# A change to a kernel

A Trainium2 kernel in raw Bass. Each change is traced through the code before it is run; then its result is given, and at the end why.

## The inputs

From the reference program:

~~~python
D_MODEL = 1024
BATCH = 1
SEQ = 512
DEPTH = 2
RMS_EPS = 1e-6
ROPE_THETA = 500000.0
HEAD_DIM = 64
ROPE_DIMS = HEAD_DIM // 4
Q_BLOCK = 128
NEG_INF = -1e30
MLSTM_HEADS = 4
MLSTM_HEAD_DIM = D_MODEL // 2 // MLSTM_HEADS
MLSTM_W = MLSTM_HEADS * MLSTM_HEAD_DIM
MLSTM_CHUNK = 64
CONV_WIDTH = 4
DIFF_HEADS = 4
DIFF_HEAD_DIM = D_MODEL // 2 // DIFF_HEADS // 2
DIFF_W = DIFF_HEADS * 2 * DIFF_HEAD_DIM
NSA_HEADS = D_MODEL // HEAD_DIM
NSA_KV_HEADS = 4
NSA_HEAD_DIM = HEAD_DIM
NSA_Q_W = NSA_HEADS * NSA_HEAD_DIM
NSA_KV_W = NSA_KV_HEADS * NSA_HEAD_DIM
CMP_BLOCK = 32
CMP_STRIDE = 16
CMP_HIDDEN = 256
SEL_BLOCK = 64
N_SEL = 6
N_LOCAL = 2
WINDOW = 256
NSA_Q_BLOCK = 32
FORCE_SCORE = 1e4
FFN_HIDDEN = -(-8 * D_MODEL // (3 * 256)) * 256
EVEN_SPLITS = (2 * MLSTM_W, MLSTM_W, MLSTM_W, MLSTM_HEADS, MLSTM_HEADS, DIFF_W, DIFF_W, DIFF_W)
ODD_SPLITS = (NSA_Q_W,) + (NSA_KV_W,) * 6 + (3 * NSA_HEADS,)
kernel_name = "hybrid_mlstm_diffattn_nsa_swiglu"
~~~

The reference program's inputs, by name, type and shape:

~~~text
x: float32 [1, 512, 1024]
l0_mix_norm: float32 [1024]
l0_w_in: float32 [1024, 3592]
l0_conv_w: float32 [4, 1024]
l0_b_igate: float32 [4]
l0_b_fgate: float32 [4]
l0_mlstm_norm: float32 [4, 128]
l0_lam_q1: float32 [64]
l0_lam_k1: float32 [64]
l0_lam_q2: float32 [64]
l0_lam_k2: float32 [64]
l0_diff_norm: float32 [4, 128]
l0_w_out: float32 [1024, 1024]
l0_ffn_norm: float32 [1024]
l0_w_gate: float32 [1024, 2816]
l0_w_up: float32 [1024, 2816]
l0_w_down: float32 [2816, 1024]
l1_mix_norm: float32 [1024]
l1_w_in: float32 [1024, 2608]
l1_cmp_pos_k: float32 [32, 64]
l1_cmp_w1_k: float32 [2048, 256]
l1_cmp_w2_k: float32 [256, 64]
l1_cmp_pos_v: float32 [32, 64]
l1_cmp_w1_v: float32 [2048, 256]
l1_cmp_w2_v: float32 [256, 64]
l1_b_gate: float32 [16, 3]
l1_w_out: float32 [1024, 1024]
l1_ffn_norm: float32 [1024]
l1_w_gate: float32 [1024, 2816]
l1_w_up: float32 [1024, 2816]
l1_w_down: float32 [2816, 1024]
final_norm: float32 [1024]
~~~

## The kernel

This version passes the check below. Parts that the changes do not touch are left out, as marked.

~~~python
from contextlib import ExitStack
import concourse.bass as bass
from concourse import mybir
ALU = mybir.AluOpType
ACT = mybir.ActivationFunctionType
AX = mybir.AxisListType
F32 = mybir.dt.float32
F32R = mybir.dt.float32r
P = 128
D = 1024
T = 512
KT = D // P
TT = T // P
# ... lines 14 to 16 left out
EPS = 1e-6
# ... lines 18 to 23 left out
LAM_INIT = 0.2
UNIT = HALF * P
VMW = 4 * (P + 1)
# ... lines 27 to 29 left out
C_CONV, C_MLN, C_DFN, C_POSK, C_POSV, PROWS = 40, 72, 76, 80, 96, 112
GAIN = [0, 8, 16, 24, 32]
K_IDENT, K_ONES, K_ROPEC, K_ROPES, K_CAUSAL, K_WIN = 0, 128, 256, 768, 1280, 1792
K_CADD, K_VIS, K_TRI, K_SEL, K_KLT, K_SA, K_SB, K_HALF, K_END = 2176, 2304, 2336, 2464, 2976, 3040, 3048, 3056, 3088
def shape_constants():
# ... lines 35 to 47 left out
    col = np.arange(P)
    c[:, K_CAUSAL + T - P:K_CAUSAL + T] = np.where(col[None, :] <= r[:, None], 0.0, -BIG)
# ... lines 50 to 52 left out
    for i in range(TT):
# ... lines 54 to 57 left out
    c[:, K_TRI:K_TRI + P] = r[:, None] <= col[None, :]
# ... lines 59 to 79 left out
AT = {unit: u for u, unit in enumerate(UNIT_LIST)}
FIRST = {name: AT[name, 0] for name, _ in UNIT_LIST}
WIDTH = {"IF": KT * 8, "GT": KT * 48, "DN0": UNIT, "DN1": UNIT}
def stage_of(u):
    return UNIT_LIST[u]
def loads_of(u):
# ... lines 86 to 92 stand in the diff
         + [("KC", 0), ("KC", 1), ("VC", 0), ("VC", 1), ("KS", 0), ("KS", 1), ("KW", 0), ("KW", 1)]
         + [("Q", m) for m in range(5)] + [("KCD", 0), ("Q", 5), ("Q", 6), ("Q", 7), ("GT", 0)]
         + [("VSW", i) for i in range(4)]
         + [("OC", k) for k in range(8)] + [("OB", k) for k in range(16)]
# ... lines 97 to 104 stand in the diff
        if kind in ("DN0", "DN1"):
            b, nxt = k % 2, 2
        elif kind in ("UP0", "UP1"):
            b, nxt = k % ABANKS, 0
        elif kind == "IF":
# ... lines 110 to 112 left out
        elif kind in ("QD", "KD", "QK", "O"):
# ... lines 114 to 124 left out
NSETS = TT * 2 * HEADS
# ... lines 126 to 146 left out
def tile_at(m, it=0, step=2):
    return slice(m * T, (m + 1) * T) if isinstance(it, int) else bass.ds(it * (step * T) + m * T, T)
def trunk(nc, A, consts, out):
    with ExitStack() as ctx:
# ... lines 151 to 157 left out
        def S(name):
            if name not in sems:
                sems[name] = ctx.enter_context(nc.semaphore(name))
            return sems[name]
        kc = place("shape_constants", K_END)
        par = place("feature_params", PROWS)
# ... lines 164 to 171 left out
        tmp = [place(f"work{s}", 516) for s in range(4)]
# ... lines 173 to 188 left out
        nmx = place("neg_max", 16)
        rsum = place("row_sum", 16)
# ... lines 191 to 196 left out
        def row(name, first, rows, dt=F32):
            return place(name, rows * T, dt, arena + 4 * first * T)
        qk = row("qk_m", 0, 8)
        vm = place("v_m", 4 * VMW, F32, arena + 4 * 8 * T)
        so = row("sig_o", 13, 4)
        qd = row("q_d", 17, 4)
# ... lines 203 to 208 stand in the diff
        osq = place("head_squares", P, F32, arena + 4 * (43 * T + 2 * P))
        mixh = [row("mix_high_m", 4, 4, F32R), row("mix_high_d", 21, 4, F32R)]
        mixl = [row("mix_low_m", 0, 4, F32R), row("mix_low_d", 17, 4, F32R)]
        xnat = row("x_rows", 29, 8)
        grow = row("gate_rows", 29, 8)
        prow = row("param_rows", 37, 1)
        lamv = row("lam_vectors", 38, 1)
        xsq = row("x_squares", 39, 2)
        ipre, fpre = row("i_pre", 41, 1)[0:4, :], row("f_pre", 42, 1)[0:4, :]
        Gh = row("ffn_high", 0, HT, F32R)
        Gl = row("ffn_low", HT, HT, F32R)
        qraw = row("q_raw", 0, 8)
        gpre = row("gate_pre", 31, 1)[0:48, :]
        selm = row("sel_mask", 0, 4)
        tk = row("topk_work", 4, 2)
        qrot = row("q_rot", 8, 8)
        ksd = row("k_sel_dup", 16, 4)
        kwd = row("k_win_dup", 20, 4)
        vsw = row("v_sel_win", 24, 4)
        oacc = row("o_rows", 28, 8)
        kvd = [row("k_cmp_dup", 28, 4), row("v_cmp_dup", 32, 4)]
        kph = row("cmp_in_high", 36, 4, F32R)
        kpl = row("cmp_in_low", 40, 4, F32R)
        sr = [row(f"score{s}", 36 + s if s < 3 else 6, 1) for s in range(4)]
        eT = [row(f"probs_T{s}", 39 + s if s < 3 else 7, 1) for s in range(4)]
        vcb = row("vc_blocks", 42, 2)
        vhid = [row(f"v_hidden{s}", 28 + s, 1) for s in range(2)]
        cT = [row(f"cmp_probs_T{i}", 36 + i, 1) for i in range(TT)]
        hrow = row("hidden_rows", 30, 1)
        hg = place("h_gained", KT * T, F32, y_at)
        orow = place("out_rows", KT * T, F32, y_at + 4 * KT * T)
        abank = [ctx.enter_context(nc.psum_tensor(f"acc{b}", [P, T], F32)) for b in range(ABANKS)]
        aux = ctx.enter_context(nc.psum_tensor("aux", [P, 4, T], F32))
        ident = kc[:, K_IDENT:K_IDENT + P]
        ones = kc[:, K_ONES:K_ONES + P]
        ropec, ropes = kc[:, K_ROPEC:K_ROPEC + T], kc[:, K_ROPES:K_ROPES + T]
        FIN = [[abank[2], abank[3]], [aux[:, 2, :], aux[:, 3, :]], [abank[1], aux[:, 1, :]], [abank[2], abank[3]]]
        TR = abank[2][:, 0:P]
        OUT = [abank[3][:, :], aux[:, 2, :]]
        def num(k):
            return (qk if k < 4 else qd)[:, (k % 4) * T:(k % 4 + 1) * T]
        def step(n):
            return (n // 16, n % 16 // 4, n % 4)
        def v_dst(name, i):
            if name == "VD":
                return vd[:, tcol(i)].rearrange("p (h n) -> p h n", n=P)
            return vm[:, i * VMW:(i + 1) * VMW].rearrange("p (h n) -> p h n", n=P + 1)[:, :, 0:P]
# ... lines 256 to 263 left out
        def ps(tile):
            b = BANK[tile][0]
            return abank[b] if b < ABANKS else aux[:, b - ABANKS, :]
        def col(m, n=P):
            return slice(m * n, (m + 1) * n)
        def tcol(m):
            return slice(m * T, (m + 1) * T)
        def bank_free(tile):
            return S(f"bank_free{BANK[tile][0]}")
        def wait_bank(eng, tile, it=0, per=0):
            n = BANK[tile][1]
            if n:
                eng.wait_ge(bank_free(tile), n + it * per)
        def wait_taken(eng, tile, it=0, per=0):
            eng.wait_ge(bank_free(tile), BANK[tile][1] + 1 + it * per)
# ... lines 279 to 325 left out
        def _(sp):
            sp.dma_start(kc[:, 0:256], consts[:, 0:256]).then_inc(S("ident_in"), 16)
# ... lines 328 to 368 left out
            sp.dma_start(kc[:, 256:K_END], consts[:, 256:K_END]).then_inc(S("consts_in"), 16)
# ... lines 370 to 379 left out
            sp.wait_ge(S("out_done"), 16 * TT)
        @block.tensor
        def _(pe):
# ... lines 383 to 388 left out
            def feature_unit(u, tile, y_ready=None, it=0, per=0, uses=0, mid=None):
# ... lines 390 to 392 left out
                for k in range(KT):
                    if y_ready:
                        pe.wait_ge(S(y_ready[0]), y_ready[1] + k)
                    mm = mm3(ps(tile)[:, :], wh[s][:, col(k)], wl[s][:, col(k)], yh[:, tcol(k)], yl[:, tcol(k)],
# ... lines 397 to 400 left out
            def token_unit(u, tiles, j, fresh=False):
                s = u % SPL
                unit_split(u)
                for i, tile in enumerate(tiles):
                    if j == 0:
                        wait_bank(pe, tile)
                    for kk in range(2):
# ... lines 408 to 411 left out
                        mm = mm3(ps(tile)[:, :], yh[:, y], yl[:, y], wh[s][:, tcol(kk)], wl[s][:, tcol(kk)],
                                 k == 0, k == KT - 1)
                mm.then_inc(S("unit_done"), 1)
            def narrow_unit(u, tile, n):
# ... lines 416 to 418 left out
                for k in range(KT):
                    mm = mm3(ps(tile)[0:n, :], wh[s][:, k * n:(k + 1) * n], wl[s][:, k * n:(k + 1) * n],
                             yh[:, tcol(k)], yl[:, tcol(k)], k == 0, k == KT - 1)
                mm.then_inc(S("unit_done"), 1)
            def norm_columns(n):
                pe.wait_ge(S("sq_sum"), 9 * n)
                for i in range(TT):
                    mm = pe.matmul(aux[:, 0, 2 * i:2 * i + 2], tmp[0][:, col(i)], ones[:, 0:2], start=True, stop=True)
                mm.then_inc(S("norm_cols"), 1)
            def norm_rows(n):
                pe.wait_ge(S("norm_diag"), n + 1)
                pe.matmul(aux[:, 1, :], ones, tmp[3][:, 0:T], start=True, stop=True).then_inc(S("norm_rows"), 1)
# ... lines 431 to 441 stand in the diff
                for q in range(4):
# ... lines 443 to 448 stand in the diff
                    norm_rows(0)
            narrow_unit(AT["IF", 0], ("IF", 0), 64)
            for j in range(4):
                token_unit(AT["VM", j], [("VM", i) for i in range(4)], j)
                if j == 2:
                    pe.wait_ge(S("gate_rows"), 7)
                    pe.wait_ge(S("consts_in"), 16)
                    for i in range(TT):
                        pe.transpose(aux[:, 0, 4 * i:4 * i + 4], grow[0:4, 3 * T + i * P:3 * T + (i + 1) * P],
                                     ident[0:4, 0:4])
                        mm = pe.transpose(aux[:, 0, 16 + 4 * i:20 + 4 * i],
                                          grow[0:4, 5 * T + i * P:5 * T + (i + 1) * P], ident[0:4, 0:4])
                    mm.then_inc(S("gate_cols"), 1)
                    for h in range(3):
                        pe.matmul(aux[:, 1 + h, :], kc[0:4, K_SEL + h * P:K_SEL + (h + 1) * P],
# ... lines 464 to 466 left out
            pe.matmul(aux[:, 0, :], kc[0:4, K_SEL + 3 * P:K_SEL + 4 * P],
                      grow[0:4, 6 * T:7 * T], start=True, stop=True).then_inc(S("negM_rows"), 1)
            def scores(n):
                m, h, i = step(n)
                if m == 0:
# ... lines 472 to 475 left out
                    else:
                        pe.wait_ge(S("d_max"), 2 * n)
# ... lines 478 to 481 left out
                else:
                    if i == 0:
                        pe.wait_ge(S("qk_done"), 2 * h + 2)
                    if n < 18:
                        pe.wait_ge(S("d_max"), 32)
                    else:
                        pe.wait_ge(S("m_weight"), n - 17)
                    for s in range(i + 1):
                        mm = pe.matmul(aux[:, n % 2, col(s)], qk[:, (4 + h) * T + s * P:(4 + h) * T + (s + 1) * P],
                                       qk[:, h * T + i * P:h * T + (i + 1) * P], start=True, stop=True)
                    mm.then_inc(S("m_scores"), 1)
            def probs_turn(n):
# ... lines 494 to 496 left out
                for s in range(n % 4 + 1):
                    mm = pe.transpose(aux[:, 3, col(s)], sn[2 * (n % 4)][:, col(s)], ident)
                mm.then_inc(S("d_turned"), 1)
            def values(n):
                m, h, i = step(n)
                if n == 0:
                    for k in range(TT):
                        wait_taken(pe, ("VD", k))
                if n == 16:
                    for k in range(TT):
# ... lines 507 to 511 left out
                    pe.wait_ge(S("d_probsT"), n + 1)
                else:
                    pe.wait_ge(S("m_weight"), n - 15)
                for s in range(i + 1):
                    if m == 0:
                        mm = pe.matmul(OUT[n % 2][:, 0:P], pT[n % 2][:, col(s)],
# ... lines 518 to 524 stand in the diff
                pe.wait_ge(S("o_scaled"), n + 1)
                if n:
                    pe.wait_ge(S("o_num"), n)
                pe.transpose(TR, osb[n % 2], ident).then_inc(S("o_turned"), 1)
            def burst(b):
                if b < 16:
# ... lines 531 to 545 left out
            def mixed_product(c, k, first, last):
                u, r = FIRST["WO0"] + c, tcol(k % 4)
                return mm3(ps(("WO0", c))[:, :], wh[u % SPL][:, col(k)], wl[u % SPL][:, col(k)],
# ... lines 549 to 765 left out
            def set_scores(n):
# ... lines 767 to 771 left out
                else:
                    pe.wait_ge(S("c_masked"), TT)
# ... lines 774 to 830 left out
        def _(act):
            def norm_y(n, m, it=0):
                act.activation(yh[:, tile_at(m, it)], hT[:, tile_at(m, it)], ACT.Copy,
                               scale=par[:, gain_at(n, m, it)]).then_inc(S("y_high"), 1)
# ... lines 835 to 841 left out
            def taken_scaled(dst, tile, i):
                act.activation(dst, ps(tile)[:, :], ACT.Copy, scale=rcol[:, i:i + 1]).then_inc(bank_free(tile), 1)
            for n, name in enumerate(("l0_mix_norm", "l0_ffn_norm", "l1_mix_norm", "l1_ffn_norm", "final_norm")):
                act.dma_start(prow[8 * n:8 * n + 8, 0:P], A[name].rearrange("(m p) -> m p", p=P))\
                   .then_inc(S("params_in"), 16)
            act.dma_start(prow[C_CONV:C_MLN, 0:P], A["l0_conv_w"].rearrange("j (m p) -> (j m) p", p=P))\
               .then_inc(S("params_in"), 16)
            act.dma_start(prow[C_MLN:C_DFN, 0:P], A["l0_mlstm_norm"]).then_inc(S("params_in"), 16)
            act.dma_start(prow[C_DFN:C_POSK, 0:P], A["l0_diff_norm"]).then_inc(S("params_in"), 16)
            act.dma_start(prow[C_POSK:C_POSV, 0:P], A["l1_cmp_pos_k"].rearrange("(c l) d -> c (l d)", l=2))\
               .then_inc(S("params_in"), 16)
            act.dma_start(prow[C_POSV:PROWS, 0:P], A["l1_cmp_pos_v"].rearrange("(c l) d -> c (l d)", l=2))\
               .then_inc(S("params_in"), 16)
            for i in range(TT):
                act.wait_ge(S("x_turned"), 2 * i + 2)
                b = 2 * i + 1
                act.activation(hT.rearrange("p (m t) -> p m t", t=T)[:, 4:8, col(i)],
                               ps(("X", b))[:, :].rearrange("p (m t) -> p m t", t=P), ACT.Copy)\
                   .then_inc(bank_free(("X", b)), 1)
            for b in range(8):
                wait_taken(act, ("X", b))
            act.wait_ge(S("par_ready"), 1)
# ... lines 864 to 879 left out
            def post(u):
                name, j = stage_of(u)
                if name in ("VM", "VD") and j == 3:
                    wait_unit(act, u)
                    for i in (0, 2):
                        act.activation(v_dst(name, i), ps((name, i))[:, :].rearrange("p (h n) -> p h n", n=P), ACT.Copy,
                                       scale=rcol[:, i:i + 1]).then_inc(bank_free((name, i)), 1)
                    if name == "VM":
                        act.wait_ge(S("negM_rows"), 4)
                        act.activation(nmb[:, tcol(3)], aux[:, 0, :], ACT.Copy).then_inc(S("negM_taken"), 1)
                elif name == "IF":
# ... lines 891 to 893 left out
                    act.activation(grow[0:4, 0:T], grow[0:4, 0:T], ACT.Exp, scale=-1.0).then_inc(S("f_soft"), 1)
                    act.wait_ge(S("f_soft"), 2)
                    act.activation(grow[0:4, 0:T], grow[0:4, 0:T], ACT.Ln, bias=1.0).then_inc(S("f_soft"), 1)
                elif name == "VM" and j == 1:
                    act.wait_ge(S("lam_sums"), 2)
                    act.activation(lame, lams, ACT.Exp).then_inc(S("lam_exps"), 1)
                elif name == "VM" and j == 2:
                    act.wait_ge(S("u_col"), 1)
                    act.activation(em2col, aux[:, 0, 16:32], ACT.Exp, scale=2.0).then_inc(S("exp_negm"), 1)
                    for h in range(3):
                        act.wait_ge(S("negM_rows"), h + 1)
                        act.activation(nmb[:, tcol(h)], aux[:, 1 + h, :], ACT.Copy).then_inc(S("negM_taken"), 1)
# ... lines 906 to 926 left out
                elif name in ("Q", "KS", "KW", "VC"):
# ... lines 928 to 932 left out
                    if (name, j) == ("Q", 4):
                        act.wait_ge(S("kc_product"), 1)
                        act.activation(kcd, ps(("KCD", 0))[:, 0:P], ACT.Copy).then_inc(bank_free(("KCD", 0)), 1)
# ... lines 936 to 981 left out
            def cmp_high(e):
# ... lines 983 to 988 left out
                act.activation(kph[:, c * CCOLS:(c + 1) * CCOLS].rearrange("p (g n) -> p g n", n=NCMP),
                               cmp_view(v, c), ACT.Identity,
                               bias=par[:, C_POSK + e:C_POSK + e + 1]).then_inc(S("cmp_high"), 1)
            def ffn_post(layer, t, c, it=0):
                n, per = HT * layer + t, 2
                if c == 0:
                    wait_taken(act, (f"UP{layer}", 2 * t), it, 1)
                    act.activation(tmp[2 * (t % 2)][:, 0:T], tmp[2 * (t % 2)][:, 0:T], ACT.Silu)\
                       .then_inc(S("silu"), 1)
                else:
                    act.wait_ge(S("ffn_prod"), n + 1 + it * per)
                    act.wait_ge(S("par_ready"), 1)
                    act.activation(Gh[:, tile_at(t, it, 2)], tmp[2 * (t % 2) + 1][:, 0:T], ACT.Copy)\
                       .then_inc(S("ffn_high"), 1)
            def down_post(layer, m, it=0):
                n = 2 + 2 * layer
                wait_taken(act, (f"DN{layer}", m), it, 1)
                act.wait_ge(S("par_ready"), 1)
                if n < 4:
                    norm_y(n, m, it)
                else:
                    act.activation(hg[:, tile_at(m, it)], hT[:, tile_at(m, it)], ACT.Copy,
                                   scale=par[:, gain_at(n, m, it)]).then_inc(S("gained"), 1)
# ... lines 1012 to 1027 left out
                    split_high(act, FIRST[f"DN{layer}"] + SPL + c)
                    if c % 2 and (layer, c) != (1, 15):
                        down_post(layer, c // 2)
            for u in range(SPL, SLOT0):
                split_high(act, u + SPL)
                post(u)
# ... lines 1034 to 1048 stand in the diff
                if n >= 2:
                    act.wait_ge(S("o_sum"), n - 1)
                act.activation(pT[n % 2][:, 0:w], aux[:, 3, 0:w], ACT.Copy).then_inc(S("d_probsT"), 1)
            def head_square(n):
                act.wait_ge(S("o_sum"), n + 1)
                if n:
                    act.wait_ge(S("o_sq"), n)
                act.activation(osq, OUT[n % 2][:, 0:P], ACT.Square, scale=(P * EPS) ** -0.5,
                               accum_out=hss[:, n:n + 1]).then_inc(S("o_sq"), 1)
            def head_scaled(n):
# ... lines 1059 to 1061 left out
                act.activation(osb[n % 2], OUT[n % 2][:, 0:P], ACT.Copy, scale=hrc[:, n:n + 1])\
                   .then_inc(S("o_scaled"), 1)
            def work(b):
                if 2 <= b < 18:
                    take_probs_T(b - 2)
                if 3 <= b < 35:
# ... lines 1068 to 1075 stand in the diff
                   .then_inc(S("mix_high"), 1)
            def silu(q):
                m = q // 2 + 4 * (q % 2)
                act.wait_ge(S("conv"), 3 * (q + 1))
                act.activation(qk[:, tcol(m)], tmp[2 + q % 2][:, 0:T], ACT.Silu).then_inc(S("qk_done"), 1)
            for s in range(SLOTS):
# ... lines 1082 to 1099 stand in the diff
                    head_high(4 + h)
                if s >= 17:
                    act.wait_ge(S("head_gated"), s - 16)
                    head_high(s - 17)
                if s >= 2:
                    work(2 * s - 3)
            act.wait_ge(S("o_num"), 31)
            head_high(3, slice(0, 3 * P))
            act.wait_ge(S("o_num"), 32)
# ... lines 1109 to 1118 left out
            for n in range(0, NSETS + 4, 2):
                for m in (n, n + 1):
# ... lines 1121 to 1127 left out
                    act.activation(sr[m % 4][:, 0:w], sr[m % 4][:, 0:w], ACT.Exp, scale=-1.0,
                                   bias=nmx[:, m % 16:m % 16 + 1], accum_out=rsum[:, m % 16:m % 16 + 1])\
                       .then_inc(S("s_exp"), 1)
                for m in (n - 4, n - 3):
                    if m >= 0 and on_act(m):
                        if m == 0:
                            act.wait_ge(S("c_sum"), 2 * TT)
                        take_probs(act, m)
            for q in range(8):
                i, half = TT - 1 - q // 2, q % 2
                act.wait_ge(S("rows_turned"), q + 1)
                act.activation(yh.rearrange("p (m t) -> p m t", t=T)[:, 4 * half:4 * half + 4, col(i)],
# ... lines 1140 to 1146 left out
            for h in range(2):
# ... lines 1148 to 1153 left out
                act.activation(hg[:, tokens], hT[:, tokens], ACT.Copy, scale=par[:, gain_at(4, 7)])\
                   .then_inc(S("half_gained"), 1)
                act.wait_ge(S("out_scale"), h + 1)
                for i in (2 * h, 2 * h + 1):
                    act.wait_ge(S("fin_high"), i + 1)
                    act.activation(orow[:, i * D + T:i * D + 2 * T], FIN[i][1][:, :], ACT.Copy,
                                   scale=rcol[:, i:i + 1]).then_inc(S("out_high"), 1)
        @block.vector
        def _(dve):
            def norm_low(n, m, it=0, step=1):
                dve.wait_ge(S("y_high"), 8 * n + m + 1 + it * 2)
                dve.scalar_tensor_tensor(out=yl[:, tile_at(m, it, 2)], in0=hT[:, tile_at(m, it, 2)],
                                         scalar=par[:, gain_at(n, m, it)],
                                         in1=yh[:, tile_at(m, it, 2)].bitcast(F32),
                                         op0=ALU.mult, op1=ALU.subtract).then_inc(S("y_low"), 1)
            def mean_square(n):
                if n == 0:
                    dve.wait_ge(S("x_sq"), TT)
# ... lines 1172 to 1175 left out
                dve.tensor_scalar(msq, src, 1.0 / D, EPS, ALU.mult, ALU.add).then_inc(S("msq"), 1)
            def norm_diag(n):
                dve.wait_ge(S("rcol"), n + 1)
                dve.tensor_tensor(tmp[3][:, 0:T].rearrange("p (i t) -> p i t", t=P),
                                  ident.unsqueeze(1).to_broadcast([P, TT, P]),
                                  rcol.unsqueeze(2).to_broadcast([P, TT, P]), ALU.mult).then_inc(S("norm_diag"), 1)
            def take(dst, tile, it=0, per=0, lo=0, hi=P, cols=slice(0, T)):
                return dve.tensor_tensor(dst, ps(tile)[lo:hi, cols], rinv[lo:hi, cols], ALU.mult)
            dve.wait_ge(S("ident_in"), 16)
# ... lines 1185 to 1200 stand in the diff
            for m in range(2, 4):
                norm_low(0, m)
            split_low(dve, 1)
            for m in range(4, KT):
                norm_low(0, m)
# ... lines 1206 to 1211 left out
            def lam_sums():
                for k in range(2):
                    a = lamv[:, 128 * k:128 * k + 64]
                    dve.tensor_tensor_reduce(a, a, lamv[:, 128 * k + 64:128 * k + 128], 1.0, 0.0, ALU.mult, ALU.add,
                                             lams[:, k:k + 1]).then_inc(S("lam_sums"), 1)
            def lam_full():
                dve.wait_ge(S("lam_exps"), 1)
                dve.tensor_scalar(neglam[:, 0:1], lame[:, 1:2], lame[:, 0:1], -LAM_INIT, ALU.subtract, ALU.add)\
# ... lines 1220 to 1222 left out
            def post(u):
# ... lines 1224 to 1227 left out
                elif name == "IF":
# ... lines 1229 to 1231 left out
                    dve.tensor_tensor(fpre, ps(("IF", 0))[32:36, :], rinv[32:36, :], ALU.mult)\
                       .then_inc(bank_free(("IF", 0)), 1)
# ... lines 1234 to 1239 left out
                elif name in ("VM", "VD") and j == 3:
                    wait_unit(dve, u)
                    for i in (1, 3):
                        dve.tensor_scalar(v_dst(name, i), ps((name, i))[:, :].rearrange("p (h n) -> p h n", n=P),
                                          rcol[:, i:i + 1], None, ALU.mult).then_inc(bank_free((name, i)), 1)
                elif name == "VSW":
                    if j == 0:
                        dve.wait_ge(S("gates_turned"), 1)
                        dve.tensor_tensor(gates.rearrange("p (i n) -> p i n", n=48),
                                          aux[:, 2, 0:192].rearrange("p (i n) -> p i n", n=48),
                                          bgate.unsqueeze(1).to_broadcast([P, TT, 48]), ALU.add)\
# ... lines 1251 to 1265 left out
                elif name in ("KS", "KW"):
# ... lines 1267 to 1271 left out
                    take(tmp[r % 2][:, 0:T], (name, j)).then_inc(bank_free((name, j)), 1)
# ... lines 1273 to 1276 left out
                elif name == "Q":
                    wait_unit(dve, u)
                    r = 12 + j
                    take(qraw[:, tcol(j)], ("Q", j)).then_inc(bank_free(("Q", j)), 1)
# ... lines 1281 to 1288 left out
                elif name in ("KC", "VC"):
# ... lines 1290 to 1301 left out
                    o.then_inc(bank_free((name, j)), 1)
                    for e in cmp_entries((name, j)):
                        cmp_low(e)
                elif name == "GT":
                    wait_unit(dve, u)
                    take(gpre, ("GT", 0), hi=48).then_inc(bank_free(("GT", 0)), 1)
# ... lines 1308 to 1312 left out
                elif name in ("WO0", "WO1"):
                    wait_unit(dve, u)
                    dve.tensor_tensor(hT[:, tcol(j)], ps((name, j))[:, :], hT[:, tcol(j)], ALU.add)\
                       .then_inc(bank_free((name, j)), 1)
# ... lines 1317 to 1328 left out
            def token_take(u, dst):
                wait_unit(dve, u)
                name, _ = stage_of(u)
                for i in (1, 3):
                    dve.tensor_scalar(dst[:, tcol(i)], ps((name, i))[:, :], rcol[:, i:i + 1], None, ALU.mult)\
                       .then_inc(bank_free((name, i)), 1)
            def cmp_shift(i):
# ... lines 1336 to 1344 left out
                dve.tensor_reduce(nmx, x3, AX.X, ALU.max).then_inc(S("c_max"), 1)
# ... lines 1346 to 1348 left out
            def cmp_probs(i):
                x3 = tmp[i % 2][:, 0:T].rearrange("p (h n) -> p h n", n=CPAD)
                dve.wait_ge(S("c_exp"), i + 1)
                dve.tensor_reduce(rsum, x3, AX.X, ALU.add).then_inc(S("c_rsum"), 1)
                dve.wait_ge(S("c_rsum"), i + 1)
                dve.reciprocal(coef, rsum).then_inc(S("c_coef"), 1)
                if i == 0:
                    dve.tensor_tensor(x3, x3, kc[:, K_VIS:K_VIS + CPAD].unsqueeze(1).to_broadcast([P, 16, CPAD]),
                                      ALU.mult).then_inc(S("c_cut"), 1)
# ... lines 1358 to 1369 left out
            def gate_rows():
# ... lines 1371 to 1377 left out
                dve.tensor_tensor_scan(g[2], g[7], g[1], 0.0, ALU.mult, ALU.add).then_inc(s, 1)
# ... lines 1379 to 1384 left out
                dve.scalar_tensor_tensor(out=g[5], in0=g[2], scalar=-1.0, in1=g[4],
                                         op0=ALU.mult, op1=ALU.subtract).then_inc(s, 1)
                dve.tensor_scalar(g[6], g[4], -1.0, None, ALU.mult).then_inc(s, 1)
            def ffn_post(layer, t, c, it=0):
# ... lines 1389 to 1391 left out
                if c == 0:
                    if t >= 2:
                        dve.wait_ge(S("ffn_prod"), n - 1 + it * 2)
                    take(tmp[2 * (t % 2)][:, 0:T], tile).then_inc(bank_free(tile), 1)
                    if t >= 1:
                        ffn_low(layer, t - 1, it)
                else:
                    take(tmp[2 * (t % 2) + 1][:, 0:T], tile).then_inc(bank_free(tile), 1)
# ... lines 1400 to 1403 left out
            def down_post(layer, m, it=0):
                wait_unit(dve, FIRST[f"DN{layer}"] + 2 * m + 1, it, 4)
                tile = (f"DN{layer}", m)
                dve.tensor_tensor(hT[:, tile_at(m, it, 2)], ps(tile)[:, :], hT[:, tile_at(m, it, 2)], ALU.add)\
                   .then_inc(bank_free(tile), 1)
# ... lines 1409 to 1440 left out
            def head_mean(n):
                m, h, i = step(n)
                dve.wait_ge(S("o_sq"), n + 1)
                if m == 0:
                    r0 = rsum[:, 2 * (n % 8):2 * (n % 8) + 1]
                    dve.scalar_tensor_tensor(out=hss[:, n:n + 1], in0=r0, scalar=r0, in1=hss[:, n:n + 1],
                                             op0=ALU.mult, op1=ALU.add).then_inc(S("o_mean"), 1)
                else:
                    den, d2 = OUT[n % 2][:, P:P + 1], densq[:, n % 4:n % 4 + 1]
                    dve.tensor_copy(d2, den).then_inc(S("o_den"), 1)
                    dve.wait_ge(S("o_den"), 2 * (n - 16) + 1)
                    dve.tensor_scalar(d2, d2, d2, em2col[:, 4 * i + h:4 * i + h + 1], ALU.mult, ALU.max)\
# ... lines 1453 to 1455 left out
            def diff_max(n):
                w = (n % 4 + 1) * P
                if n >= 4:
                    dve.wait_ge(S("d_turned"), n - 3)
                for j in range(2):
                    s, c = 2 * (n % 4) + j, 2 * (n % 8) + j
                    dve.wait_ge(S("d_scores"), 2 * n + j + 1)
                    dve.tensor_tensor_reduce(sn[s][:, 0:w], aux[:, j, 0:w], kc[:, K_CAUSAL + T - w:K_CAUSAL + T],
                                             -(HD ** -0.5), BIG, ALU.add, ALU.min, nmx[:, c:c + 1])\
                       .then_inc(S("d_max"), 1)
            def diff_mix(n):
                w, c = (n % 4 + 1) * P, 2 * (n % 8)
                a, b = sn[2 * (n % 4)][:, 0:w], sn[2 * (n % 4) + 1][:, 0:w]
                s = S("d_scale")
                dve.wait_ge(S("d_exp"), 2 * n + 2)
                dve.reciprocal(coef[:, c:c + 1], rsum[:, c + 1:c + 2]).then_inc(s, 1)
                dve.wait_ge(s, 2 * n + 1)
                dve.tensor_scalar(coef[:, c + 1:c + 2], coef[:, c:c + 1], rsum[:, c:c + 1], neglam[:, 0:1],
                                  ALU.mult, ALU.mult).then_inc(s, 1)
                dve.wait_ge(s, 2 * n + 2)
# ... lines 1476 to 1488 stand in the diff
                k = h if m else 4 + h
                gain = par[:, C_MLN + k:C_MLN + k + 1]
                dve.wait_ge(S("o_turned"), n + 1)
                if k == 3:
                    dve.wait_ge(S("sig_o"), 1)
                    dve.scalar_tensor_tensor(out=num(k)[:, col(i)], in0=TR, scalar=gain,
                                             in1=so[:, 3 * T + i * P:3 * T + (i + 1) * P],
                                             op0=ALU.mult, op1=ALU.mult).then_inc(S("o_num"), 1)
                else:
                    dve.tensor_scalar(num(k)[:, col(i)], TR, gain, None, ALU.mult).then_inc(S("o_num"), 1)
            def work(b):
                if b < 16:
                    diff_max(b)
                elif 17 <= b < 33:
                    weigh(b - 1)
                if 5 <= b < 37:
                    head_num(b - 5)
                if 1 <= b < 17:
                    diff_mix(b - 1)
            def head_low(k, turn, cols=slice(0, T)):
                h = k % 4
                r = slice(h * T + cols.start, h * T + cols.stop)
                dve.wait_ge(S("mix_high"), turn + 1)
                dve.tensor_tensor(mixl[k // 4][:, r], num(k)[:, cols], mixh[k // 4][:, r].bitcast(F32), ALU.subtract)\
                   .then_inc(S("mix_low"), 1)
            for s in range(SLOTS):
# ... lines 1515 to 1520 left out
                if name in ("QD", "KD"):
                    if s >= 2:
                        dve.wait_ge(S("rope_done"), 3 * (s - 1))
                    take(tmp[s % 2][:, 0:T], (name, j)).then_inc(bank_free((name, j)), 1)
                    wait_taken(dve, (name, j))
                    rope_swap(s, tmp[s % 2][:, 0:T])
                elif name == "QK":
# ... lines 1528 to 1531 left out
                    take(tmp[q % 2][:, 3:3 + T], (name, j)).then_inc(bank_free((name, j)), 1)
                else:
                    take(so[:, tcol(j)], (name, j)).then_inc(bank_free((name, j)), 1)
                if e >= 0:
                    work(e)
                split_low(dve, u + SPL)
                if name == "QK":
# ... lines 1539 to 1542 left out
                    for k in (2, 1, 0):
                        if k < 2:
                            dve.wait_ge(S("conv"), 3 * q + 2 - k)
                        dve.scalar_tensor_tensor(out=acc, in0=tmp[q % 2][:, k:k + T],
                                                 scalar=par[:, C_CONV + 8 * k + j:C_CONV + 8 * k + j + 1], in1=acc,
                                                 op0=ALU.mult, op1=ALU.add).then_inc(S("conv"), 1)
# ... lines 1549 to 1555 stand in the diff
                    work(e + 1)
            head_low(3, 7, slice(0, 3 * P))
            work(2 * SLOTS - 4)
            head_low(3, 8, slice(3 * P, T))
            for u in range(FIRST["WO0"], FIRST["UP0"]):
                if u < FIRST["UP0"] - 1:
# ... lines 1562 to 1570 left out
            def select_step(k):
# ... lines 1572 to 1581 left out
                if k == 0:
                    dve.tensor_reduce(ph.rearrange("p (g n) -> p g n", n=CPAD),
                                      tmp[1][:, 0:T].rearrange("p (g h n) -> p g n h", h=4, n=CPAD), AX.X, ALU.add)\
                       .then_inc(s, 1)
                elif k == 1:
                    dve.tensor_reduce(imp, j4[:, :, 0:3], AX.X, ALU.add).then_inc(s, 1)
                elif k == 2:
                    dve.scalar_tensor_tensor(out=imp, in0=j4[:, :, 3], scalar=0.5, in1=imp, op0=ALU.mult, op1=ALU.add)\
                       .then_inc(s, 1)
                elif k == 3:
                    dve.scalar_tensor_tensor(out=i8, in0=ph.rearrange("p (g j r) -> p g j r", j=8, r=4)[:, :, 0:7, 3],
                                             scalar=0.5, in1=i8, op0=ALU.mult, op1=ALU.add).then_inc(s, 1)
                elif k == 4:
                    dve.tensor_tensor(s3, imp.rearrange("p (g j) -> p g j", j=8),
                                      kc[:, K_SA:K_SA + 8].unsqueeze(1).to_broadcast([P, 4, 8]), ALU.mult)\
                       .then_inc(s, 1)
                elif k == 5:
                    dve.tensor_tensor(s3, s3, kc[:, K_SB:K_SB + 8].unsqueeze(1).to_broadcast([P, 4, 8]), ALU.add)\
# ... lines 1600 to 1606 left out
                elif k == 8:
                    dve.tensor_tensor(eq.rearrange("p (g m) -> p g m", m=64), eq.rearrange("p (g m) -> p g m", m=64),
                                      kc[:, K_KLT:K_KLT + 64].unsqueeze(1).to_broadcast([P, 4, 64]), ALU.mult)\
# ... lines 1610 to 1612 left out
                elif k == 10:
                    dve.tensor_reduce(rank, gt.rearrange("p (b k) -> p b k", k=8), AX.X, ALU.add).then_inc(s, 1)
                elif k == 11:
                    dve.tensor_scalar(selb, rank, NSEL - 0.5, -BIG, ALU.is_ge, ALU.mult).then_inc(s, 1)
# ... lines 1617 to 1622 left out
            def cmp_out(i):
                dve.wait_ge(S("gates"), 1)
                for half in range(2):
# ... lines 1626 to 1628 left out
                    dve.tensor_tensor(oacc[:, i * D + half * T:i * D + (half + 1) * T].rearrange("p (h d) -> p h d", d=HD),
                                      ps(tile)[:, :].rearrange("p (h d) -> p h d", d=HD),
                                      g.unsqueeze(2).to_broadcast([P, 8, HD]), ALU.mult).then_inc(bank_free(tile), 1)
            cmp_out(0)
            cmp_out(1)
            def set_max(n):
# ... lines 1635 to 1647 left out
                dve.tensor_tensor_reduce(sr[n % 4][:, 0:w], aux[:, n % 2, 0:w], mask, -(HD ** -0.5), BIG,
                                         ALU.add, ALU.min, nmx[:, n % 16:n % 16 + 1]).then_inc(S("s_max"), 1)
            def batch_out(b):
# ... lines 1651 to 1654 left out
                dve.reciprocal(coef[:, c:c + 8], rsum[:, c:c + 8]).then_inc(S("s_recip"), 1)
# ... lines 1656 to 1661 left out
                dve.tensor_tensor(tmp[b % 2][:, 0:T].rearrange("p (h d) -> p h d", d=HD),
                                  ps(tile)[:, :].rearrange("p (h d) -> p h d", d=HD),
                                  coef[:, c:c + 8].unsqueeze(2).to_broadcast([P, 8, HD]), ALU.mult)\
                   .then_inc(bank_free(tile), 1)
# ... lines 1666 to 1691 left out
            for h in range(2):
# ... lines 1693 to 1697 left out
                dve.tensor_scalar(msq[:, 2 * h:2 * h + 2],
                                  aux[:, 0, 4 * h:4 * h + 4].rearrange("p (i w) -> p i w", w=2)[:, :, 0],
                                  1.0 / D, EPS, ALU.mult, ALU.add).then_inc(S("msq"), 1)
# ... lines 1701 to 1706 left out
        def _(pool):
            pool.memset(neghalf, -0.5).then_inc(S("half_ready"), 1)
            pool.wait_ge(S("half_ready"), 1)
            pool.memset(vm.rearrange("p (s n) -> p s n", n=P + 1)[:, :, P:P + 1], 1.0).then_inc(S("ones_in"), 1)
# ... lines 1711 to 1717 left out
            for hc in range(2):
# ... lines 1719 to 1721 left out
                pool.dma_start(w2v[:, col(hc, HD)], A["l1_cmp_w2_v"][hc * P:(hc + 1) * P, :])\
# ... lines 1723 to 1726 left out
            def rope(r, src, dst):
# ... lines 1728 to 1730 left out
                pool.tensor_tensor(a, src, ropec, ALU.mult).then_inc(s, 1)
                pool.tensor_tensor(b, b, ropes, ALU.mult).then_inc(s, 1)
# ... lines 1733 to 1743 left out
            def ffn(layer):
                rms(1 + 2 * layer)
                def product(t, it=0):
                    pool.wait_ge(S("silu"), HT * layer + t + 1 + it * 2)
                    wait_taken(pool, (f"UP{layer}", 2 * t + 1), it, 1)
                    up = tmp[2 * (t % 2) + 1][:, 0:T]
                    pool.tensor_tensor(up, tmp[2 * (t % 2)][:, 0:T], up, ALU.mult).then_inc(S("ffn_prod"), 1)
# ... lines 1751 to 1757 left out
                with pool.Fori(0, KT // 2 - layer) as it:
                    sum_square(n, 0, it)
                    sum_square(n, 1, it)
                if layer == 1:
                    sum_square(n, 6)
# ... lines 1763 to 1792 stand in the diff
                if s >= 2:
# ... lines 1794 to 1804 stand in the diff
            for m in range(KT):
                sum_square(1, m)
            ffn(0)
            rms(2)
            for r in range(8, 12):
                rope(r, tmp[r % 2][:, 0:T], tmp[r % 2][:, 0:T])
            for j in range(8):
                if j < 2:
                    pool.wait_ge(S("dup_done"), 3 + j)
                rope(12 + j, qraw[:, tcol(j)], qrot[:, tcol(j)])
# ... lines 1815 to 1851 left out
~~~

## The check

Each version is built for the chip and then run in the instruction-level simulator with its race detector on. The run must end, and the outputs must be finite and agree with the reference within bounds. A version can fail by a data race, a semaphore race, a deadlock, NaN or inf, wrong values, a read of memory that it has not written, or a refusal by the build. The simulator fills memory that was never written with NaN and refuses most reads of bytes that still belong to an earlier tile.

## Change 1, to the kernel above

~~~diff
--- before.py
+++ after.py
@@ -86,7 +86,7 @@
     return 2 if stage_of(u)[0] == "VSW" else 1
 def loads_in_slot(u):
     return sum(loads_of(v) for v in range(u % RAW, u + 1, RAW))
-TILES = ([("X", b) for b in range(4)] + [("PAR", 0)] + [("X", b) for b in range(4, 8)]
+TILES = ([("X", b) for b in range(8)] + [("PAR", 0)]
          + [("VD", i) for i in range(4)] + [("IF", 0)] + [("VM", i) for i in range(4)]
          + [unit for unit in L0_UNITS if unit[0] in ("QD", "KD", "QK", "O")]
          + [("WO0", m) for m in range(8)] + [("UP0", t) for t in range(2 * HT)] + [("DN0", m) for m in range(8)]
@@ -97,8 +97,9 @@
          + [("WO1", m) for m in range(8)] + [("UP1", t) for t in range(2 * HT)] + [("DN1", m) for m in range(8)])
 SLOTS = 20
 SLOT0 = AT["QD", 0]
-def score_at(n):
-    return n + (n >= 16)
+DECAY_AT = (9, 17, 21, 25)
+def block_at(i):
+    return i * (i + 1) // 2 * P
 def plan_banks():
     bank, used, nxt, turn = {}, [0] * 8, 0, 0
     for kind, k in TILES:
@@ -203,6 +204,7 @@
         kd = row("k_d", 21, 4)
         vd = row("v_d", 25, 4)
         sn = [row(f"step{s}", 29 + s, 1) for s in range(8)]
+        decay = [row("decay0", 13, 3), row("decay1", 29, 3)]
         nmb = row("neg_m_rows", 37, 4)
         pT = [row(f"diff_probs_T{s}", 41 + s, 1) for s in range(2)]
         osb = [place(f"head_rows{s}", P, F32, arena + 4 * (43 * T + s * P)) for s in range(2)]
@@ -431,11 +433,6 @@
             pe.wait_ge(S("ident_in"), 16)
             for b in range(8):
                 i, half = b // 2, b % 2
-                if b == 4:
-                    pe.wait_ge(S("params_in"), 160)
-                    wait_bank(pe, ("PAR", 0))
-                    pe.transpose(ps(("PAR", 0))[:, 0:PROWS], prow[0:PROWS, 0:P], ident[0:PROWS, 0:PROWS])\
-                      .then_inc(S("par_turned"), 1)
                 if half == 0:
                     pe.wait_ge(S(f"x_in{i}"), 16)
                 wait_bank(pe, ("X", b))
@@ -443,6 +440,10 @@
                     m = 4 * half + q
                     mm = pe.transpose(ps(("X", b))[:, col(q)], xnat[:, i * D + m * P:i * D + (m + 1) * P], ident)
                 mm.then_inc(S("x_turned"), 1)
+            pe.wait_ge(S("params_in"), 160)
+            wait_bank(pe, ("PAR", 0))
+            pe.transpose(ps(("PAR", 0))[:, 0:PROWS], prow[0:PROWS, 0:P], ident[0:PROWS, 0:PROWS])\
+              .then_inc(S("par_turned"), 1)
             for j in range(4):
                 token_unit(AT["VD", j], [("VD", i) for i in range(4)], j, True)
                 if j == 2:
@@ -518,7 +519,7 @@
                                        vd[:, s * T + h * P:s * T + (h + 1) * P], start=(s == 0), stop=(s == i))
                     else:
                         v = s * VMW + h * (P + 1)
-                        mm = pe.matmul(OUT[n % 2][:, 0:P + 1], sn[2 * (n % 4) + 1][:, col(s)], vm[:, v:v + P + 1],
+                        mm = pe.matmul(OUT[n % 2][:, 0:P + 1], sn[4 + n % 4][:, col(s)], vm[:, v:v + P + 1],
                                        start=(s == 0), stop=(s == i))
                 mm.then_inc(S("o_sum"), 1)
             def head_turn(n):
@@ -1034,15 +1035,15 @@
             def exponentials(n):
                 m, h, i = step(n)
                 w = (i + 1) * P
-                if m == 0:
-                    for j in range(2):
-                        s, c = 2 * (n % 4) + j, 2 * (n % 8) + j
-                        act.wait_ge(S("d_max"), 2 * n + j + 1)
-                        act.activation(sn[s][:, 0:w], sn[s][:, 0:w], ACT.Exp, scale=-1.0, bias=nmx[:, c:c + 1],
-                                       accum_out=rsum[:, c:c + 1]).then_inc(S("d_exp"), 1)
-                else:
-                    act.wait_ge(S("m_log"), n - 15)
-                    act.activation(sn[2 * (n % 4)][:, 0:w], sn[2 * (n % 4)][:, 0:w], ACT.Exp).then_inc(S("m_exp"), 1)
+                for j in range(2):
+                    s, c = 2 * (n % 4) + j, 2 * (n % 8) + j
+                    act.wait_ge(S("d_max"), 2 * n + j + 1)
+                    act.activation(sn[s][:, 0:w], sn[s][:, 0:w], ACT.Exp, scale=-1.0, bias=nmx[:, c:c + 1],
+                                   accum_out=rsum[:, c:c + 1]).then_inc(S("d_exp"), 1)
+            def decay_exp(h):
+                act.wait_ge(S("m_log"), h + 1)
+                d = decay[h % 2][:, 0:block_at(4)]
+                act.activation(d, d, ACT.Exp).then_inc(S("m_exp"), 1)
             def take_probs_T(n):
                 w = (n % 4 + 1) * P
                 act.wait_ge(S("d_turned"), n + 1)
@@ -1068,8 +1069,10 @@
                     head_square(b - 3)
                 if 4 <= b < 36:
                     head_scaled(b - 4)
-                if b < 32:
+                if b < 16:
                     exponentials(b)
+                if b - 3 in DECAY_AT:
+                    decay_exp(DECAY_AT.index(b - 3))
             def head_high(k, cols=slice(0, T)):
                 h = k % 4
                 act.activation(mixh[k // 4][:, h * T + cols.start:h * T + cols.stop], num(k)[:, cols], ACT.Copy)\
@@ -1082,18 +1085,20 @@
                 u = SLOT0 + s
                 name, j = UNIT_LIST[u]
                 split_high(act, u + SPL)
-                if 9 <= s <= 16:
-                    silu(s - 9)
                 if name == "QK":
                     q = s - 8
                     wait_taken(act, (name, j))
                     act.activation(tmp[2 + q % 2][:, 0:T], tmp[q % 2][:, 3:3 + T], ACT.Copy,
                                    scale=par[:, C_CONV + 24 + j:C_CONV + 25 + j]).then_inc(S("conv_first"), 1)
+                if s >= 2:
+                    work(2 * s - 4)
+                if s == 10:
+                    silu(0)
+                if 10 <= s <= 16:
+                    silu(s - 9)
                 if name == "O":
                     wait_taken(act, (name, j))
                     act.activation(so[:, tcol(j)], so[:, tcol(j)], ACT.Sigmoid).then_inc(S("sig_o"), 1)
-                if s >= 2:
-                    work(2 * s - 4)
                 if s in (6, 8, 10, 12):
                     h = (s - 6) // 2
                     act.wait_ge(S("o_num"), 4 * h + 4)
@@ -1185,16 +1190,15 @@
             dve.memset(hid, 0.0).then_inc(S("pads"), 1)
             for b in range(0, 8, 2):
                 i = b // 2
-                if b == 4:
-                    dve.wait_ge(S("par_turned"), 1)
-                    dve.tensor_copy(par, ps(("PAR", 0))[:, 0:PROWS]).then_inc(bank_free(("PAR", 0)), 1)
-                    wait_taken(dve, ("PAR", 0))
-                    dve.tensor_scalar(par[:, C_MLN:C_DFN], par[:, C_MLN:C_DFN], EPS ** -0.5, None, ALU.mult)
-                    dve.tensor_scalar(par[:, C_DFN:C_POSK], par[:, C_DFN:C_POSK], (1.0 - LAM_INIT) * EPS ** -0.5, None,
-                                      ALU.mult).then_inc(S("par_ready"), 1)
                 dve.wait_ge(S("x_turned"), b + 1)
                 dve.tensor_copy(hT.rearrange("p (m t) -> p m t", t=T)[:, 0:4, col(i)],
                                 ps(("X", b))[:, :].rearrange("p (m t) -> p m t", t=P)).then_inc(bank_free(("X", b)), 1)
+            dve.wait_ge(S("par_turned"), 1)
+            dve.tensor_copy(par, ps(("PAR", 0))[:, 0:PROWS]).then_inc(bank_free(("PAR", 0)), 1)
+            wait_taken(dve, ("PAR", 0))
+            dve.tensor_scalar(par[:, C_MLN:C_DFN], par[:, C_MLN:C_DFN], EPS ** -0.5, None, ALU.mult)
+            dve.tensor_scalar(par[:, C_DFN:C_POSK], par[:, C_DFN:C_POSK], (1.0 - LAM_INIT) * EPS ** -0.5, None,
+                              ALU.mult).then_inc(S("par_ready"), 1)
             for m in range(2):
                 norm_low(0, m)
             split_low(dve, 0)
@@ -1476,13 +1480,16 @@
                 dve.scalar_tensor_tensor(out=a, in0=b, scalar=coef[:, c + 1:c + 2], in1=a,
                                          op0=ALU.mult, op1=ALU.add).then_inc(S("d_mix"), 1)
             def weigh(n):
-                w = (n % 4 + 1) * P
+                m, h, i = step(n)
+                w = (i + 1) * P
                 dve.wait_ge(S("m_scores"), n - 15)
-                dve.wait_ge(S("m_cut"), n - 15)
+                dve.wait_ge(S("m_cut"), h + 1)
                 if n >= 20:
                     dve.wait_ge(S("o_sum"), n - 3)
-                dve.scalar_tensor_tensor(out=sn[2 * (n % 4) + 1][:, 0:w], in0=aux[:, n % 2, 0:w],
-                                         scalar=float(P) ** -0.5, in1=sn[2 * (n % 4)][:, 0:w],
+                else:
+                    dve.wait_ge(S("d_turned"), 16)
+                dve.scalar_tensor_tensor(out=sn[4 + n % 4][:, 0:w], in0=aux[:, n % 2, 0:w],
+                                         scalar=float(P) ** -0.5, in1=decay[h % 2][:, block_at(i):block_at(i) + w],
                                          op0=ALU.mult, op1=ALU.mult).then_inc(S("m_weight"), 1)
             def head_num(n):
                 m, h, i = step(n)
@@ -1549,7 +1556,10 @@
                 if s in (7, 9, 11, 13):
                     head_low(4 + (s - 7) // 2, (s - 7) // 2)
                 if s >= 17:
-                    head_low(s - 17, s - 13)
+                    h = s - 17
+                    dve.wait_ge(S("sig_o"), h + 2)
+                    dve.tensor_tensor(num(h), num(h), so[:, tcol(h)], ALU.mult).then_inc(S("head_gated"), 1)
+                    head_low(h, 4 + h)
                 if e >= 0:
                     if 4 <= e + 1 < 36:
                         head_mean(e - 3)
@@ -1763,30 +1773,39 @@
             def head_power(n):
                 pool.wait_ge(S("o_mean"), n + 1)
                 pool.tensor_tensor(hrc[:, n:n + 1], hss[:, n:n + 1], neghalf[:, 0:1], ALU.pow).then_inc(S("o_rms"), 1)
-            def decay_log(n):
-                m, h, i = step(n)
-                a = sn[2 * (n % 4)]
-                if n == 16:
+            def decay_log(h, i):
+                d = decay[h % 2]
+                if h == 0:
                     pool.wait_ge(S("negM_taken"), 4)
-                if n < 20:
-                    pool.wait_ge(S("d_turned"), n - 3)
+                elif h == 1:
+                    pool.wait_ge(S("d_turned"), 14)
                 else:
-                    pool.wait_ge(S("m_weight"), n - 19)
+                    pool.wait_ge(S("m_weight"), 4 * h - 4)
                 for s in range(i + 1):
-                    o = pool.tensor_scalar(a[:, col(s)], nmb[:, h * T + i * P:h * T + (i + 1) * P],
+                    o = pool.tensor_scalar(d[:, block_at(i) + s * P:block_at(i) + (s + 1) * P],
+                                           nmb[:, h * T + i * P:h * T + (i + 1) * P],
                                            ucol[:, 4 * s + h:4 * s + h + 1], 0.0, ALU.add, ALU.min)
-                o.then_inc(S("m_log"), 1)
-            def decay_cut(n):
-                d = sn[2 * (n % 4)][:, col(n % 4)]
-                pool.wait_ge(S("m_exp"), n - 15)
-                pool.tensor_tensor(d, d, kc[:, K_TRI:K_TRI + P], ALU.mult).then_inc(S("m_cut"), 1)
+                if i == 3:
+                    o.then_inc(S("m_log"), 1)
+            def decay_cut(h):
+                pool.wait_ge(S("m_exp"), h + 1)
+                for i in range(TT):
+                    d = decay[h % 2][:, block_at(i) + i * P:block_at(i + 1)]
+                    o = pool.tensor_tensor(d, d, kc[:, K_TRI:K_TRI + P], ALU.mult)
+                o.then_inc(S("m_cut"), 1)
             def work(b):
                 if 4 <= b < 36:
                     head_power(b - 4)
-                if 16 <= b < 32:
-                    decay_cut(b)
-                if 15 <= b < 31:
-                    decay_log(b + 1)
+                for h in range(4):
+                    if b == DECAY_AT[h]:
+                        decay_log(h, 0)
+                        decay_log(h, 1)
+                    if b == DECAY_AT[h] + 1:
+                        decay_log(h, 2)
+                    if b == DECAY_AT[h] + 2:
+                        decay_log(h, 3)
+                    if b == DECAY_AT[h] + 3:
+                        decay_cut(h)
             rms(0)
             pool.wait_ge(S("consts_in"), 16)
             for s in range(SLOTS):
@@ -1794,11 +1813,6 @@
                     work(2 * s - 4)
                 if s < 8:
                     rope(s, tmp[s % 2][:, 0:T], (kd if s % 2 else qd)[:, tcol(s // 2)])
-                if s >= 17:
-                    h = s - 17
-                    pool.wait_ge(S("sig_o"), h + 2)
-                    pool.wait_ge(S("o_num"), 20 + 4 * h)
-                    pool.tensor_tensor(num(h), num(h), so[:, tcol(h)], ALU.mult).then_inc(S("head_gated"), 1)
                 if s >= 2:
                     work(2 * s - 3)
             clear_sum(1)
~~~

### Trace

1. Hunks in order.
- `TILES`: `("PAR", 0)` moves behind all eight `X` tiles, which changes bank numbers and `bank_free` counts.
- `score_at` goes; `DECAY_AT` and `block_at` come.
- `decay` names arena rows 13 to 15 and 29 to 31.
- PE: the `PAR` transpose moves behind the `X` loop.
- PE `values`: the m operand becomes `sn[4 + n % 4]`.
- ACT: `exponentials` keeps only the d half; `decay_exp(h)` is new, with `m_log` and `m_exp` now counted per head. `silu` and the sigmoid move behind `work(2 * s - 4)`.
- DVE: the `par` copy moves behind the `X` copies; `weigh` has new operands and waits; the head gate comes over from Pool.
- Pool: `decay_log(h, i)` and `decay_cut(h)` are per head; the gate goes.

2. `PAR` move. PE transposes all `X` tiles, then waits `params_in` 160. DVE copies X tiles 0, 2, 4, 6 and then waits `par_turned`. ACT takes the odd ones, then waits `par_ready`. Does any X copy wait on par? The printed ones wait only `x_turned`, and PE's X transposes wait `x_in` and the bank. There is no cycle. The second scaled write carries `par_ready` for both, on one strict FIFO queue.

3. `score_at`. No printed line calls it. The burst body (531 to 545) and the planner tail are left out, so a use there cannot be tested. It is not counted as a finding.

4. `decay` space. `block_at(4)` = 10 * 128 = 1280, and three rows hold 1536. `vm` ends at 8 * 512 + 2064 = 6160 floats, while row 13 starts at 6656, so they do not touch. `decay0` overlays `so[:, 0:3T]`, and `decay1` overlays `sn[0..2]`. Every one of the ten blocks is written by `decay_log(h, 0..3)` before `decay_exp` reads 0:1280.

5. `decay0` against `so`. The second user, h = 2, is last read by `weigh(27)` at b = 28, which is slot 16; it reads columns 768 to 1279. `so` is written from slot 16 on by DVE itself. Could slot 16 hurt? The order of the O units is not printed. If slot 16 is j = 0 it writes columns 0 to 511, last read by `weigh(26)` at b = 27 in slot 15; if it is j = 3 it writes row 16, outside `decay0`. Slot 17 comes behind `weigh(27)` on the same queue. Either order keeps the data.

6. `decay1` against `sn`. h = 1 starts at b = 17 with `pool.wait_ge(S("d_turned"), 14)`. The turns of n = 12 and 13 read `sn[0]` and `sn[2]`; `sn[1]` was read by `diff_mix(12)` ahead of its turn. That covers rows 29 to 31. Reuse by h = 2 waits `m_weight` 4 (n = 16 to 19), and by h = 3 waits 8 (n = 20 to 23). Each count matches the last reader of its half.

7. `weigh` output. `sn[4..7]` belong to d steps n = 14 and 15 last, and `d_turned` 16 covers them. From n = 20 on, `o_sum` n - 3 means `values(n - 4)` is done. PE reads the same `sn[4 + n % 4]` under `m_weight` n - 15.

8. Decay schedule for cycles. For h = 0, Pool logs at b = 9, 10, 11 (`m_log` 1), ACT exponentiates at b = 12, Pool cuts at b = 12, and `weigh(16)` at b = 17 needs `m_cut` 1. Pool's `head_power(8)` precedes the cut, which is what ACT's `head_scaled(8)` in `work(12)` needs first. For h = 3 the cut is at b = 28, and `weigh(28)` is at b = 29. No cycle appears.

9. Gate on DVE. It reads `num(h)`, written by earlier `head_num` on the same engine, and the `o_num` wait has gone. The Trainium skill's Vector engine page says a same-engine read after write is not safe by the pipeline flush alone. Does another wait cover it? In slot 17 `work(30)` runs `head_num(25)`, which waits `o_turned` 26; PE issued that turn after `pe.wait_ge(S("o_num"), n)` with n = 25, at least 20. Slot 18 gives 27 against 24, and slot 19 gives 29 against 28. The chain through PE orders it. `sig_o` h + 2 comes from ACT in slot 17 + h. ACT's `work(2s - 4)` now stands before it and needs `head_mean(26)` in slot 17, whose DVE place is in left-out lines, presumably at the slot's head; no cycle is shown.

10. ACT `silu` move. Formerly `silu(s - 9)` ran in slots 9 to 16 ahead of the conv start. Now the order in a slot is conv start, `work`, then `if s == 10: silu(0)` and `if 10 <= s <= 16: silu(s - 9)`. By hand:
- slot 8: q = 0, `act.activation(tmp[2 + q % 2][:, 0:T], tmp[q % 2]...` writes `tmp[2]`.
- slot 9: q = 1 writes `tmp[3]`; no `silu` runs.
- slot 10: q = 2 writes `tmp[2]` again. Only afterwards does `silu(0)` run, reading `tmp[2 + 0 % 2]` = `tmp[2]`, and then `silu(1)` reads `tmp[3]`.

Does the wait rescue it? `act.wait_ge(S("conv"), 3 * (q + 1))` asks 3 for q = 0, which is long met. The bytes of q = 0 were overwritten with the first tap of q = 2 before their reader was issued. Middle slot 12: q = 4 writes `tmp[2]`, whose former owner q = 2 was read by `silu(2)` in slot 11, so only the first trip breaks. The last, `silu(7)` in slot 16, has no conv start beside it.

11. What DVE does meanwhile. In slot 10, after conv start 2, DVE runs the three `scalar_tensor_tensor(out=acc, ..., in1=acc)` steps for q = 2. The definition of `acc` is in left-out lines, but `silu` reads the finished sum from `tmp[2 + q % 2]`, so for q = 2 `acc` must be `tmp[2]`. ACT's `silu(0)`, behind `work(16)`, waits only `conv` 3, while these steps are what raise it from 6 to 9. Nothing printed makes them follow `silu(0)`: in the old order its place ahead of conv start 2 sufficed. So an ACT read of `tmp[2]` and DVE writes of `tmp[2]` are unordered. ACT's own read after its conv-start write also has no wait on that write.

12. Weighing. The decay rearrangement, the gate and the `PAR` move hold on the printed lines. The `silu` delay leaves two buffers for three live sums at slot 10. The values of q = 0 (`qk` row 0) would be wrong on every schedule, and before any output is compared the race detector should meet the unordered accesses to `tmp[2]`. An unseen DVE wait on `qk_done` would leave wrong values, and still the unwaited read on ACT. The forecast is a data race, with wrong values as the second possibility.

Verdict before the run: it fails with a data race (chance of passing: 4 in 100).

### Result

The version failed with a data race.

~~~text
RaceCondition: Single-core race (core 0)
READ(work2_65) without proper synchronization with prior op WRITE(work2_65) which is Activation instruction #139, but this READ is only synchronized with Activation instructions through #135.
Prior Instruction I-5712 : ACT Activation wait:S[bank_free1]>=9 out=[dt.float32@work2_65_set:[[516, 128], [1, 512]]] in=[dt.float32@work0_63_set+3:[[516, 128], [1, 512]], 0, dt.float32@feature_params_50_set+65:[[112, 128], [1, 1]], 0] func=ActivationFunctionType.Copy  update:S[conv_first]++1
Current Instruction I-5723 : ACT Activation wait:S[conv]>=3 out=[dt.float32@qk_m_89_set:[[4096, 128], [1, 512]]] in=[dt.float32@work2_65_set:[[516, 128], [1, 512]], 0, 1, 0] func=ActivationFunctionType.Silu  update:S[qk_done]++1
~~~

## Trying a fix

Step 10 found this. The write of `work2_65`, Activation #139 (I-5712), is the conv start of q = 2; the Silu waiting `conv` 3 (I-5723) is `silu(0)`, covered only through #135. Moving `silu(0)` ahead of that start, still in slot 10, keeps it behind slot 9's exponentials.

~~~diff
--- before.py
+++ after.py
@@ -1086,4 +1086,6 @@
                 name, j = UNIT_LIST[u]
                 split_high(act, u + SPL)
+                if s == 10:
+                    silu(0)
                 if name == "QK":
                     q = s - 8
@@ -1093,6 +1095,4 @@
                 if s >= 2:
                     work(2 * s - 4)
-                if s == 10:
-                    silu(0)
                 if 10 <= s <= 16:
                     silu(s - 9)
~~~

`silu(0)` now reads the finished sum under `conv` 3 before q = 2 takes `tmp[2]`; the q = 2 taps need that start's output, so they follow too. Later calls already read one slot before reuse. No buffer or count changes. The remaining risks are a cycle between PE's wait on `qk_done` 2 and ACT's `work(16)`, which rests on the unseen burst body, and another fault hidden by the first. Chance of passing: 80 in 100.

The patched version failed with a data race.

~~~text
RaceCondition: Single-core race (core 0)
WRITE(work2_65) without proper synchronization with prior op READ(work2_65) which is Activation instruction #139, but this WRITE is only synchronized with Activation instructions through #134.
Prior Instruction I-5712 : ACT Activation wait:S[conv]>=3 out=[dt.float32@qk_m_89_set:[[4096, 128], [1, 512]]] in=[dt.float32@work2_65_set:[[516, 128], [1, 512]], 0, 1, 0] func=ActivationFunctionType.Silu  update:S[qk_done]++1
Current Instruction I-5714 : ACT Activation wait:S[bank_free1]>=9 out=[dt.float32@work2_65_set:[[516, 128], [1, 512]]] in=[dt.float32@work0_63_set+3:[[516, 128], [1, 512]], 0, dt.float32@feature_params_50_set+65:[[112, 128], [1, 1]], 0] func=ActivationFunctionType.Copy  update:S[conv_first]++1
~~~

### A second try, on top of the first

The first fault is gone; the patch fell short. In slot 10 `silu(0)` (I-5712, Activation #139, waiting `conv` 3) now reads `work2_65` first, but the conv start of q = 2 (I-5714), adding to `conv_first`, writes it while waiting only `bank_free1` 9. That covers ACT through #134, so the queue's order alone does not protect the read. Change 1 had moved `silu` so that the two came close together. A repair has to wait for the reader's completion. Start q reuses the buffer of `silu(q - 2)`, which makes increment q - 1 of `qk_done`: 1 for q = 2, 2 for q = 3, up to 6 for q = 7. `silu(q - 1)` is issued later in the same slot, so it cannot fill the count. The wait at the start covers the same reuse in slots 11 to 15 too.

~~~diff
--- before.py
+++ after.py
@@ -1090,4 +1090,6 @@
                 if name == "QK":
                     q = s - 8
+                    if q >= 2:
+                        act.wait_ge(S("qk_done"), q - 1)
                     wait_taken(act, (name, j))
                     act.activation(tmp[2 + q % 2][:, 0:T], tmp[q % 2][:, 3:3 + T], ACT.Copy,
~~~

Each start from q = 2 on now follows the completed read of its buffer, and DVE's taps follow through the start's output. The awaited `silu` always stands earlier on ACT and waits only `conv` counts of earlier slots, so this wait adds no cycle. Space and increments stay as they were. The later slots have not been reached: the burst body's `qk_done` waits, `decay` reuse and the gate could still hide a fault. Chance of passing: 78 in 100.

The patched version passed the check.

The pass confirms both parts together: `silu(0)` ahead of the start, and the start behind its completion. That cures the fault and keeps `silu(0)` in slot 10; the patched version was not run on a chip. No run shows whether slots 11 to 15 needed the wait. Both tries' claim that DVE's taps follow the start rests on left-out lines (1539 to 1542). The last try's "Change 1 had moved `silu` so that the two came close together" is wrong: change 1 put `silu(0)` behind the start, and the first try put it directly ahead.

## Why change 1 failed

The check's rule decides both runs: an ACT read after an ACT write, and an ACT write after an ACT read, of the same bytes each need synchronisation. In the first kernel `silu(s - 9)` ran ahead of the conv start, so `silu(0)` came in slot 9, a slot before the overwrite.

A chip would give wrong values (not run). The Trainium skill's PSUM page makes ScalarE's queue strict FIFO, and in change 1 the overwrite stands first in code order, so a wait added to `silu(0)` alone would still give `qk` row 0 the data of q = 2.

The trace in hindsight. The forecast was right. Step 10 decided it. Step 11 put the ACT and DVE pair first and ACT's own write and read second; the first message names the latter.

Step 11 inferred `acc` from left-out lines; the ACT pair does not need it. Step 9 guessed the place of DVE's `head_mean(26)`, step 3 left `score_at` open, and step 5 did not know the order of the O units. The patched version leaves those places as they are and passed, which settles these doubts for the simulator. The wrong values of step 12 were not reached, as the race stopped the run.

The trace looked for the right order of reader and overwrite. The first try's run showed that the right order on one queue was not enough without a wait between the two. So step 11's "its place ahead of conv start 2 sufficed", said of DVE's taps, does not carry over to ACT's own start: in the old order, waits met in between must also have covered the read for that.

To carry over. When a read of an alternating buffer moves later in a loop body, list per trip who writes and reads each buffer, and check that the read stands before the next overwrite and that a wait, direct or through a chain of other waits, orders the overwrite behind its completion, on the same engine too, where an explicit drain also serves.
